# A change to a kernel

A Trainium2 kernel in raw Bass. Each change is traced through the code before it is run; then its result is given, and at the end why.

## The inputs

From the reference program:

~~~python
D_MODEL = 1024
BATCH = 1
SEQ = 256
DEPTH = 1
GRID_W = 64
CTX_LEN = 256
CONV_W = 3
M_HEADS = 4
M_HEAD_DIM = 128
M_WIDTH = M_HEADS * M_HEAD_DIM
M_CHUNK = 64
A_HEADS = 4
A_SUB_DIM = 64
A_V_DIM = 2 * A_SUB_DIM
A_WIDTH = A_HEADS * A_V_DIM
Q_BLOCK = 128
ROPE_BASE = 10000.0
ROPE_FREQS = A_SUB_DIM // 4
S_HEADS = 8
S_HEAD_DIM = 64
S_WIDTH = S_HEADS * S_HEAD_DIM
S_GROUPS = 2
S_STATE = 128
S_CHUNK = 64
S_CONV_DIM = S_WIDTH + 2 * S_GROUPS * S_STATE
D_FF = 2816
N_BRANCH = 3
N_MOD = 6
IN_SPLITS = (2 * M_WIDTH, M_WIDTH, M_WIDTH, 4 * M_HEADS, A_WIDTH, A_WIDTH, A_WIDTH, S_WIDTH, S_CONV_DIM, 2 * S_HEADS, N_BRANCH * D_MODEL)
D_IN = sum(IN_SPLITS)
NORM_EPS = 1e-6
DEPTH_2 = 2
EPS = 1e-6
DN_QK_HEADS = 8
DN_V_HEADS = 16
DN_HEAD_DIM = 128
DN_REP = DN_V_HEADS // DN_QK_HEADS
DN_KEY_W = DN_QK_HEADS * DN_HEAD_DIM
DN_VAL_W = DN_V_HEADS * DN_HEAD_DIM
DN_CONV_W = 2 * DN_KEY_W + DN_VAL_W
DN_IN_W = DN_CONV_W + DN_VAL_W + 4 * DN_V_HEADS
DN_CONV = 5
DN_CHUNK = 64
def setup_inputs(seed=0):
    out = dict(first_inputs(seed))
    for name, value in second_inputs(seed + 1).items():
        if name != "x":
            out[name + "_2"] = value
    return out
def setup_inputs(seed=0):
    import zlib
    import numpy as np
    out = dict(_drawn_inputs(seed))
    spreads = {}
    factors = {'norm1_g': 3.078,
     'norm2_g': 2.901,
     'm_conv_b': 8.0,
     'm_igate_b': 50.567,
     'm_norm_g': 7.459,
     'a_qnorm_g': 8.0,
     'a_knorm_g': 8.0,
     'a_lambda': 5.462,
     'a_subln_g': 5.267,
     's_conv_b': 7.396,
     's_d': 51.117,
     's_norm_g': 4.965,
     'norm1_g_2': 6.471,
     'norm2_g_2': 33.559,
     'final_g_2': 7.35,
     'dn_norm_g_2': 8.0,
     'att_qn_g_2': 8.0,
     'att_kn_g_2': 8.0}
    for name, (base, spread) in spreads.items():
        noise = np.random.default_rng([zlib.crc32(name.encode()), seed]).standard_normal(out[name].shape)
        drawn = base * np.exp(spread * noise) if base else spread * noise
        out[name] = jnp.asarray(drawn.astype(out[name].dtype))
    for name, factor in factors.items():
        out[name] = (out[name] * factor).astype(out[name].dtype)
    return out
~~~

## The kernel

This version passes the check below. Parts that the changes do not touch are left out, as marked.

~~~python
import itertools
import math
from contextlib import ExitStack
import numpy as np
import concourse.bass as bass
from concourse import mybir
F32 = mybir.dt.float32
U32 = mybir.dt.uint32
ALU = mybir.AluOpType
ACT = mybir.ActivationFunctionType
AX = mybir.AxisListType.X
D = 1024
# ... lines 13 to 42 left out
class Steps:
    def __init__(self, sems, name, by=1):
        self.sems, self.name, self.by = sems, name, by
# ... lines 46 to 49 left out
    def sem(self, key):
        return self.sems(self.name + "_" + stage(key))
    def up(self, *key):
# ... lines 53 to 60 left out
        return self.sem(key[0]), self.by
# ... lines 62 to 64 left out
    def of(self, *key):
        if self.counting:
            return None, 0
        at = self.table[key]
        return at if isinstance(at, tuple) else (self.sem(key[0]), at)
class Engine:
    def __init__(self, e, steps):
        self.e, self.steps, self.known = e, steps, {}
    def wait_ge(self, sem, n):
        if n > self.known.get(id(sem), 0):
            self.known[id(sem)] = n
            self.e.wait_ge(sem, n)
    def __call__(self):
        if self.steps.last:
            self.wait_ge(*self.steps.last)
        return self.e
# ... lines 81 to 89 left out
        self.aps, self.table = aps, {}
# ... lines 91 to 103 left out
class Ring:
    def __init__(self, aps, sems):
        self.aps, self.sems, self.end = aps, sems, {}
        self.reset()
    def reset(self):
        self.used, self.loaded = 0, 0
        self.count = [0] * len(self.aps)
        self.seen = [0] * len(self.aps)
    def use(self, p, kt, w):
        i = self.used % len(self.aps)
        self.seen[i] += 16
        p.wait_ge(self.sems[i], self.seen[i])
        self.used += 1
        return self.aps[i][:, 0:kt * w].rearrange("p (k n) -> p k n", k=kt)
    def done(self, *free, back=1):
        self.end[self.used - back] = free
    def lend(self):
        self.used += 1
        return self.used - 1
    def load(self, s, src, kt, w):
        i = self.loaded % len(self.aps)
        for f in self.end.get(self.loaded - len(self.aps), ()):
            s.wait_ge(*f)
        self.count[i] += 16
        self.loaded += 1
        s.e.dma_start(self.aps[i][:, 0:kt * w], src).then_inc(self.sems[i], 16)
    def skip(self):
        self.loaded += 1
# ... lines 132 to 158 left out
def weave_lag(gens, each=None, lag=1):
    live, gens, n = [], list(gens), 0
    while gens or live:
        if gens and n % lag == 0:
            live.append(gens.pop(0))
        n += 1
        for g in list(live):
            try:
                next(g)
            except StopIteration:
                live.remove(g)
        if each:
            each()
# ... lines 172 to 181 left out
def run(gen):
    for _ in gen:
        pass
class Kernel:
    def __init__(self, nc, I, out, stop=99):
        self.nc, self.I, self.out, self.stop = nc, I, out, stop
        self.ctx = ExitStack()
        made = {}
        def sems(name):
            if name not in made:
                made[name] = self.ctx.enter_context(nc.semaphore(name))
            return made[name]
        self.P, self.V, self.A, self.G = (Steps(sems, n) for n in ("pe", "dve", "act", "pool"))
        self.D = Steps(sems, "dma", 16)
# ... lines 196 to 200 left out
        slots = [self.alloc(4096) for _ in range(4)]
        self.rings = [Ring(slots[0:3], [sems(f"early{i}") for i in range(3)]),
                      Ring(slots, [sems(f"ring{i}") for i in range(4)])]
        self.rows_ring = Ring([slots[3][:, 0:2048], slots[3][:, 2048:4096]], [sems(f"wrow{i}") for i in range(2)])
        self.ring = self.rings[0]
        self.sems = sems
        self.memory()
    def alloc(self, n):
# ... lines 209 to 217 left out
    def row(self, name):
        o, l = RO[name]
        return self.rows[:, o:o + l]
    def memory(self):
        self.cols, self.rows = self.alloc(NCOL), self.alloc(NROW)
# ... lines 223 to 238 left out
    def all_done(self, e, stage):
        for S in (self.P, self.V, self.A, self.G):
            if S is not e.steps and (stage + ".end",) in S.table:
                e.wait_ge(*S.of(stage + ".end"))
    def sp_setup(self, s):
        I, D = self.I, self.D
        s.e.dma_start(self.cols, I["cols"]).then_inc(*D.up("cols.in", 0))
        s.e.dma_start(self.rows, I["rows"].to_broadcast([128, NROW])).then_inc(*D.up("rows.in", 0))
        s.e.dma_start(self.x[:, 0:2, :], I["ctx"][0].rearrange("(t p) n -> p t n", p=128)).then_inc(*D.up("ctx.in", 0))
        s.e.dma_start(self.x[:, 2:4, :], I["x"][0].rearrange("(t p) n -> p t n", p=128)).then_inc(*D.up("x.in", 0))
    def pool_setup(self, g):
        g.wait_ge(*self.D.of("cols.in", 0))
        g.wait_ge(*self.D.of("rows.in", 0))
# ... lines 252 to 258 left out
    def ready(self, e):
        e.wait_ge(*self.D.of("cols.in", 0))
        e.wait_ge(*self.D.of("rows.in", 0))
# ... lines 262 to 267 left out
    def pe_mod(self, p):
        def second(n):
            p.wait_ge(*self.A.of("mod.row", n))
# ... lines 271 to 274 left out
            t.then_inc(*self.P.up("mod.tr", n))
            self.banks.give(("mod.tr", n), self.V.of("mod.M", n))
        p.wait_ge(*self.A.of("set.cs", 0))
        for n in range(4):
            ch = self.ring.use(p, 8, 512)
            b = self.banks.take(p, "mod.mm", n)
            mm(p, b[0:2, :], [(self.cs[:, k, 0:2], ch[:, k, :]) for k in range(8)]).then_inc(*self.P.up("mod.mm", n))
# ... lines 282 to 287 left out
    def act_mod(self, a):
        for n in range(4):
            a.wait_ge(*self.P.of("mod.mm", n))
            if n > 1:
                a.wait_ge(*self.P.of("mod.tr", n - 2))
            act(a, self.mrow[n % 2][0:2, :], self.banks.at("mod.mm", n)[0:2, :], ACT.Copy
                ).then_inc(*self.A.up("mod.row", n))
    def dve_mod(self, v):
        for n in range(4):
            v.wait_ge(*self.P.of("mod.tr", n))
            v().tensor_tensor(self.M[0][:, 4 * n:4 * n + 4, :],
                              self.banks.at("mod.tr", n)[:, 0:8].rearrange("p (a b) -> p a b", b=2),
# ... lines 300 to 307 stand in the diff
        for r in range(lo, hi):
            s.e.dma_start(self.crow[r], self.I["crow"][r:r + 1, :].to_broadcast([128, 1024])
                          ).then_inc(*self.D.up("crow.in", r))
    def act_crow(self, a, lo, hi):
        for r in range(lo, hi):
            a.wait_ge(*self.D.of("crow.in", hi - 1))
            act(a, self.crow[r], self.crow[r], ACT.Silu).then_inc(*self.A.up("crow.silu", r))
    def dve_dots(self, v):
        V = self.V
        for n, (m, j0, conds) in enumerate(self.DOTS):
            w = self.rows_ring.use(v, 2, 1024)
            for j in range(2):
                for c, r in conds:
                    v.wait_ge(*self.A.of("crow.silu", r))
                    last = j == 1 and (c, r) == conds[-1]
                    v().tensor_tensor_reduce(self.spare, w[:, j, :], self.crow[r], 1.0, 0.0, ALU.mult, ALU.add,
                                             self.M[m][:, j0 + j, c:c + 1]
                                             ).then_inc(*(V.up("mod.dot", n) if last else V.up("mod.d")))
                    if last:
                        self.rows_ring.done(V.of("mod.dot", n))
                    if last and j0 == 46:
                        self.dve_bias(v, m)
                    yield
    def dve_bias(self, v, m):
        M, b = self.M[m], self.col(("b_mod", "ada_b0", "ada_b1")[m])
        for c, (lo, hi) in enumerate((((16, 48), (0, 0)), ((0, 48), (0, 48)), ((0, 48), (0, 16)))[m]):
            if hi:
                v().tensor_tensor(M[:, lo:hi, c], M[:, lo:hi, c], b[:, lo:hi], ALU.add).then_inc(*self.V.up("mod.b"))
# ... lines 336 to 350 left out
    def dve_norm(self, v, key, m, x, tiles, gname, M, shift, scale, hT):
        V, ab, nc = self.V, m["ab"], 2 if 0 in tiles else 1
# ... lines 353 to 357 left out
        for k in range(8):
            v.wait_ge(*self.P.of(key + ".tr", k))
            b = self.banks.at(key + ".tr", k)
            for lo, c in ((0, 1), (2, 0)):
                if lo in tiles:
# ... lines 363 to 365 left out
                    t.then_inc(*(V.up(key + ".hT", k) if lo == 2 or 2 not in tiles else V.up(key + ".hTc")))
# ... lines 367 to 415 left out
        for half in range(2):
# ... lines 417 to 422 left out
        for half in range(2):
# ... lines 424 to 435 left out
    def dve_transposes(self, v, key, dst, n, every=False):
# ... lines 437 to 457 left out
        V = self.V
# ... lines 459 to 469 left out
        V = self.V
# ... lines 471 to 501 left out
        P, V, A = self.P, self.V, self.A
# ... lines 503 to 524 left out
        P, V, A = self.P, self.V, self.A
# ... lines 526 to 562 left out
    def act_mgates(self, a, m):
        for d in range(2):
# ... lines 565 to 568 left out
            Fr = m["rows"][d]["Fr"]
# ... lines 570 to 573 left out
    def sp_mproj(self, s, rows):
        W = self.I["w_in"]
        self.ring.load(s, self.I["w_gate"], 8, 32)
        for c in range(4):
            self.ring.load(s, W[c], 8, 512)
            if c == 1:
# ... lines 580 to 595 stand in the diff
        ch = self.ring.use(p, 8, 32)
        b = self.banks.take(p, "mg.G")
        mm(p, b[0:32, :], [(ch[:, k, :], hT[:, k, :]) for k in range(8)]).then_inc(*P.up("mg.G", 0))
        self.ring.done(P.of("mg.G", 0))
        self.banks.give(("mg.G",), V.of("mg.G", 0))
        side = self.pe_mgates(p, m)
        for c, s in ((0, LAT), (1, ALL)):
            ch = self.ring.use(p, 8, 512)
            for _ in self.pe_channels(p, "ml.p", ch, hT, range(4), s, lambda j: V.of("ml.conv", j), 4 * c):
                next(side, None)
            self.ring.done(P.of("ml.p", 4 * c + 3))
        for name, tiles in (("v", (0, 1, 2, 3)), ("o", (2, 3))):
            ch = self.ring.use(p, 8, 512)
# ... lines 609 to 613 left out
        P, V, A = self.P, self.V, self.A
# ... lines 615 to 626 left out
        for _ in range(6):
# ... lines 628 to 632 left out
        P, V, A = self.P, self.V, self.A
# ... lines 634 to 646 left out
    def pe_mhead(self, p, m, n):
        P, V, A, w = self.P, self.V, self.A, n % 3
        i, h = divmod(n, 4)
        p.wait_ge(*A.of("ml.qk", 7))
        b = self.banks.take(p, "mh.qk", n)
        p.e.matmul(b, m["qT"][:, h, 128 * i:128 * i + 128], m["kT"][:, h, :], start=True, stop=True
                   ).then_inc(*P.up("mh.qk", n))
        self.banks.give(("mh.qk", n), V.of("mh.w1", n))
        for d in range(2):
            p.wait_ge(*V.of("mg.col", d))
            b = self.banks.take(p, "mh.a", n, d)
            p.e.matmul(b, self.ident[0:4, h:h + 1].to_broadcast([4, 128]), m["rows"][d]["ar"], start=True, stop=True
                       ).then_inc(*P.up("mh.a", n, d))
            self.banks.give(("mh.a", n, d), V.of("mh.d", n, d))
        yield
        yield
        p.wait_ge(*V.of("mh.w", n))
        b = self.banks.take(p, "mh.tr", n)
        for j in range(4):
            t = p.e.transpose(b[:, H4[j]], m["E"][w][0][:, H4[j]], self.ident)
        t.then_inc(*P.up("mh.tr", n))
        self.banks.give(("mh.tr", n), A.of("mh.wT", n))
        yield
        p.wait_ge(*A.of("mh.wT", n))
        p.wait_ge(*A.of("ml.v", 3))
        b = self.banks.take(p, "mh.y", n)
        mm(p, b[:, 0:128], [(m["PT"][w][:, j, :], m["v"][:, j, H4[h]]) for j in range(4)]).then_inc(*P.up("mh.y", n))
        self.banks.give(("mh.y", n), V.of("mh.y", n))
    def dve_mhead(self, v, m, n):
        P, V, A, G, w = self.P, self.V, self.A, self.G, n % 3
# ... lines 677 to 701 left out
    def act_mhead(self, a, m, n):
        w = n % 3
        for d in range(2):
            E = m["E"][w][d]
            a.wait_ge(*self.V.of("mh.d", n, d))
            act(a, E, E, ACT.Exp).then_inc(*self.A.up("mh.e", n, d))
        yield
        yield
        a.wait_ge(*self.P.of("mh.tr", n))
        if n > 2:
            a.wait_ge(*self.P.of("mh.y", n - 3))
        act(a, m["PT"][w], heads(self.banks.at("mh.tr", n), 4), ACT.Copy).then_inc(*self.A.up("mh.wT", n))
        yield
# ... lines 715 to 729 left out
        V, P = self.V, self.P
# ... lines 731 to 773 left out
        P, V, A = self.P, self.V, self.A
# ... lines 775 to 798 left out
    def dve_sgates(self, v, m):
        P, V, A = self.P, self.V, self.A
        s1, s2 = m["s1"], m["s2"]
        for d in range(2):
# ... lines 803 to 824 left out
            for n in range(2):
                seq, run = self.seen_from(d, n), None
                for j in reversed(seq):
                    if run is None:
# ... lines 829 to 831 left out
                        run = e["run"][n]
                        t = v().tensor_copy(run, tot[:, j:j + 1])
                    else:
                        ts(v, w[:, H4[j]], c[:, H4[j]], run, None, ALU.add, None).then_inc(*V.up("sg.wc"))
                        t = v().tensor_tensor(run, run, tot[:, j:j + 1], ALU.add)
                    t.then_inc(*(V.up("sg.run", d, n) if j == seq[0] else V.up("sg.runj")))
# ... lines 838 to 848 left out
    def act_sgates(self, a, m):
        A, V = self.A, self.V
        for d in range(2):
# ... lines 852 to 858 left out
            for n in range(2):
                a.wait_ge(*V.of("sg.run", d, n))
# ... lines 861 to 865 left out
                yield
# ... lines 867 to 876 stand in the diff
        ch = self.ring.use(p, 8, 512)
        for _ in self.pe_tokens(p, "sp.z", ch, hT, (2, 3), 512, lambda i: A.of("sp.z", i)):
            next(side, None)
        self.ring.done(P.of("sp.z", 3))
        free = lambda j: V.of("sp.conv", j)
        ch = self.ring.use(p, 8, 512)
        for _ in self.pe_channels(p, "sp.p", ch, hT, range(4), ALL, free):
            next(side, None)
        self.ring.done(P.of("sp.p", 3))
        ch = self.ring.use(p, 8, 512)
        for js, s in (((0, 1), ALL), ((2, 3), LAT)):
            for _ in self.pe_channels(p, "sp.p", ch, hT, js, s, free, 4):
                next(side, None)
        self.ring.done(P.of("sp.p", 7))
# ... lines 891 to 899 left out
        P, V, A = self.P, self.V, self.A
# ... lines 901 to 916 left out
        P, V, A = self.P, self.V, self.A
# ... lines 918 to 931 left out
    def pe_shead(self, p, m, i, h, by):
        P, V, A = self.P, self.V, self.A
        it, n = 2 + i, 8 * i + h
        for d in range(2):
            b = self.banks.take(p, "sh.s", n, d)
            p.e.matmul(b[:, 0:128], self.ident[0:8, h:h + 1].to_broadcast([8, 128]), m["d"][d]["S"][:, H4[it]],
                       start=True, stop=True).then_inc(*P.up("sh.s", n, d))
            self.banks.give(("sh.s", n, d), V.of("sh.d", n, d))
        yield
        yield
        p.wait_ge(*V.of("sh.w", n))
        p.e.matmul(by[:, 64 * h:64 * h + 64], m["E"][n % 3][2], m["xk"][:, it, 64 * h:64 * h + 64], start=True, stop=True
                   ).then_inc(*P.up("sh.y", n))
    def dve_shead(self, v, m, i, h):
        P, V, A, G = self.P, self.V, self.A, self.G
# ... lines 947 to 963 left out
    def act_shead(self, a, m, i, h):
        n = 8 * i + h
        for d in range(2):
            E = m["E"][n % 3][d]
            a.wait_ge(*self.V.of("sh.d", n, d))
            act(a, E, E, ACT.Exp).then_inc(*self.A.up("sh.e", n, d))
        yield
        yield
    def pool_shead(self, g, m, i, h):
        n = 8 * i + h
        for d in range(2):
# ... lines 975 to 977 left out
            g().affine_select(out=E, in_=E, compare_op=ALU.is_ge, fill=0.0, base=0, pattern=[[s, 128]],
# ... lines 979 to 985 stand in the diff
            p.wait_ge(*e)
        for i in range(2):
            by = self.banks.take(p, "so.by", i)
            for g in range(2):
                q = 2 * i + g
                b = self.banks.take(p, "so.cb", q)
                for j in range(4):
                    t = p.e.matmul(b[:, H4[j]], m["BT"][:, g, H4[j]], m["CT"][:, g, 128 * i:128 * i + 128],
                                   start=True, stop=True)
                t.then_inc(*P.up("so.cb", q))
                self.banks.give(("so.cb", q), A.of("so.cb", q))
                for d in range(2):
                    seq = self.seen_from(d, self.SORDER[d].index(2 + i) - 2)
                    bd = self.banks.take(p, "so.off", q, d)
                    for n, j in enumerate(seq):
                        p.wait_ge(*V.of("so.xw", q, d, n))
                        p.wait_ge(*A.of("so.cb", q))
# ... lines 1003 to 1009 stand in the diff
    def dve_sout(self, v, m, yT, each):
        P, V, A = self.P, self.V, self.A
# ... lines 1012 to 1014 left out
        for i in range(2):
            it = 2 + i
            for g in range(2):
# ... lines 1018 to 1038 left out
                weave_lag([self.dve_shead(v, m, i, 4 * g + hh) for hh in range(4)], each)
            v.wait_ge(*P.of("sh.y", 8 * i + 7))
            v().tensor_tensor(ys[:, i, :], ys[:, i, :], self.banks.at("so.by", i), ALU.add).then_inc(*V.up("so.yi", i))
# ... lines 1042 to 1044 left out
            v.wait_ge(*A.of("sp.z", 3))
            v().tensor_tensor(ys[:, i, :], ys[:, i, :], m["z"][:, i, :], ALU.mult).then_inc(*V.up("so.yz"))
# ... lines 1047 to 1053 stand in the diff
                q = 2 * i + g
                a.wait_ge(*P.of("so.cb", q))
# ... lines 1056 to 1062 stand in the diff
            for q in range(2):
                weave_lag([self.pool_shead(g, m, i, 4 * q + hh) for hh in range(4)])
# ... lines 1065 to 1074 left out
        r["PT"], r["sm"] = [self.a3(4, 128) for _ in range(3)], [self.alloc(8) for _ in range(3)]
        return r
# ... lines 1077 to 1087 stand in the diff
        lm = m["lm"][:, 0:128].rearrange("p (a c) -> p a c", a=2)
# ... lines 1089 to 1097 left out
        V = self.V
# ... lines 1099 to 1172 left out
        P, V, A, w = self.P, self.V, self.A, n % 3
# ... lines 1174 to 1199 left out
        P, V, A, w = self.P, self.V, self.A, n % 3
# ... lines 1201 to 1219 left out
        P, V, A, w = self.P, self.V, self.A, n % 3
# ... lines 1221 to 1249 left out
    def sp_gload(self, s, lo, hi):
        for c in range(lo, hi):
            self.ring.load(s, self.I["w_in"][10 + c], 8, 512)
    def sp_gstore(self, s, lo, hi):
        for n in range(lo, hi):
            c, i = divmod(n, 2)
            s.wait_ge(*self.A.of("mr.raw", n))
            s.e.dma_start(self.grest[:, i, 512 * c:512 * c + 512], self.gst[n % 2]
                          ).then_inc(*self.D.up(f"gout{'ab'[n % 2]}.out", n))
    def pe_gates(self, p):
        for c in range(6):
            ch = self.ring.use(p, 8, 512)
            for n, _ in enumerate(self.pe_tokens(p, f"mr.g{c}", ch, self.hT, (2, 3), 512,
                                                 lambda i: self.A.of("mr.raw", 2 * c + i - 2))):
                if n:
                    self.ring.done(self.P.of(f"mr.g{c}", 3))
                yield
    def act_gates_raw(self, a):
        for n in range(12):
            a.wait_ge(*self.P.of(f"mr.g{n // 2}", 2 + n % 2))
            if n > 1:
                a.wait_ge(*self.D.of(f"gout{'ab'[n % 2]}.out", n - 2))
            act(a, self.gst[n % 2], self.banks.at(f"mr.g{n // 2}", 2 + n % 2), ACT.Copy).then_inc(*self.A.up("mr.raw", n))
            yield
# ... lines 1274 to 1280 stand in the diff
        s.e.dma_start(m["sg"], self.grest).then_inc(*self.D.up("gback.in", 0))
# ... lines 1282 to 1288 stand in the diff
        P, V, A = self.P, self.V, self.A
        for half in range(2):
            for br in range(3):
                ch = self.ring.use(p, 4, 512)
                for i in range(2):
                    k_ = (half, br, i)
                    b = self.banks.take(p, "mr.b", *k_)
                    mm(p, b, [(yT[:, 4 * br + k, 128 * i:128 * i + 128], ch[:, k, :]) for k in range(4)]
                       ).then_inc(*P.up("mr.b", *k_))
                    self.banks.give(("mr.b", *k_), V.of("mr.m", *k_))
                self.ring.done(P.of("mr.b", half, br, 1))
# ... lines 1300 to 1303 left out
        for half in range(2):
# ... lines 1305 to 1314 left out
    def act_merge(self, a, m):
        A, P = self.A, self.P
        a.wait_ge(*self.D.of("gback.in", 0))
        for half in range(2):
            for br in range(3):
                s = m["sg"][:, :, 1024 * br + 512 * half:1024 * br + 512 * half + 512]
                act(a, s, s, ACT.Sigmoid).then_inc(*A.up("mr.g", half, br))
# ... lines 1322 to 1324 left out
    def dve_merge(self, v, m, some):
        P, V, A, x = self.P, self.V, self.A, self.x
        for half in range(2):
            for br in range(3):
                for i in range(2):
                    k_ = (half, br, i)
                    v.wait_ge(*P.of("mr.b", *k_))
                    v.wait_ge(*A.of("mr.g", half, br))
# ... lines 1333 to 1335 left out
                    v().tensor_tensor(m["tmp"] if br else dst, b, g_, ALU.mult).then_inc(*V.up("mr.m", *k_))
                    if br:
                        v().tensor_tensor(dst, dst, m["tmp"], ALU.add).then_inc(*V.up("mr.sum", *k_))
                some(4)
# ... lines 1340 to 1343 left out
        for half in range(2):
# ... lines 1345 to 1349 left out
                v().tensor_tensor(x[:, 2 + i, s], x[:, 2 + i, s], m["tmp"], ALU.add).then_inc(*V.up("mr.x"))
# ... lines 1351 to 1364 stand in the diff
        for c in range(11):
            ch = self.ring.use(p, 8, 512)
            run(self.pe_channels(p, "ff.up", ch, self.hT, range(4), LAT, lambda j: V.of("ff.conv", j), 4 * c))
            self.ring.done(P.of("ff.up", 4 * c + 3))
        bs = [self.banks.take(p, "ff.y", n) for n in range(4)]
        p.wait_ge(*V.of("ff.act", 21))
        for c in range(6):
            kt = 4 if c < 5 else 2
            ch = self.ring.use(p, kt, 1024)
# ... lines 1374 to 1379 left out
            self.ring.done(P.of("ff.y", c, 3))
        for n in range(4):
            self.banks.give(("ff.y", n), V.of("ff.yx", n))
    def dve_ffn(self, v, m, some):
        P, V, A, x = self.P, self.V, self.A, self.x
        self.dve_bcast(v, "ff", self.M[0][:, 40:48, 0], m["wide"])
        for j in range(44):
# ... lines 1387 to 1389 left out
            if j % 2:
                v.wait_ge(*A.of("ff.silu", j))
                v().tensor_tensor(m["act"][:, j // 2, :], acc[:, LAT], m["acc"][(j - 1) % 4][:, LAT], ALU.mult
                                  ).then_inc(*V.up("ff.act", j // 2))
                some(2)
        some(99)
        v.wait_ge(*A.of("ff.row", 1))
        for n in range(4):
            i, half = divmod(n, 2)
# ... lines 1399 to 1456 left out
        P, V, A, hT = self.P, self.V, self.A, self.hT
# ... lines 1458 to 1495 left out
        P, V, A, G = self.P, self.V, self.A, self.G
# ... lines 1497 to 1512 left out
        P, V, A, G = self.P, self.V, self.A, self.G
# ... lines 1514 to 1551 left out
        P, V, A, G = self.P, self.V, self.A, self.G
# ... lines 1553 to 1579 left out
        P, V, A, G = self.P, self.V, self.A, self.G
# ... lines 1581 to 1614 left out
        P, V, A = self.P, self.V, self.A
# ... lines 1616 to 1634 left out
        P, V, A = self.P, self.V, self.A
# ... lines 1636 to 1663 left out
        P, V, A, G = self.P, self.V, self.A, self.G
# ... lines 1665 to 1729 left out
        P, V, G = self.P, self.V, self.G
# ... lines 1731 to 1737 left out
        for _ in range(5):
            yield
    def dve_base(self, v, m, k):
        P, V, G = self.P, self.V, self.G
# ... lines 1742 to 1773 left out
        for _ in range(5):
            yield
    def pe_base(self, p, m, k):
# ... lines 1777 to 1780 left out
        p.e.matmul(b, m["block"], m["prod"][0], start=True, stop=True).then_inc(*self.P.up("in.ab", k))
# ... lines 1782 to 1786 left out
        P, V, A, G = self.P, self.V, self.A, self.G
# ... lines 1788 to 1822 left out
        P, V = self.P, self.V
# ... lines 1824 to 1859 left out
        for _ in range(4):
            yield
    def pool_inverse(self, g, m, k):
        P, V, G = self.P, self.V, self.G
        def block(l, d):
# ... lines 1865 to 1887 left out
        P, V, A, G = self.P, self.V, self.A, self.G
# ... lines 1889 to 1944 left out
        P, V, A, G = self.P, self.V, self.A, self.G
# ... lines 1946 to 2006 left out
        P, V, A = self.P, self.V, self.A
# ... lines 2008 to 2033 left out
        P, V, G = self.P, self.V, self.G
# ... lines 2035 to 2075 left out
        P, V, A = self.P, self.V, self.A
# ... lines 2077 to 2098 left out
        P, V, A, x = self.P, self.V, self.A, self.x
# ... lines 2100 to 2133 left out
    def mem_peer(self, layer, tiles):
# ... lines 2135 to 2158 left out
        r["uvsem"] = [self.sems(f"uv{layer}_{i}") for i in range(7)]
# ... lines 2160 to 2172 left out
    def act_query(self, a, m, k, c, lo, hi):
        t0 = m["t0"]
        for j in range(4):
            r = min(lo - t0, 1)
            a.wait_ge(*self.P.of(f"{k}.q{c}{r}", j))
            act(a, m["qry"][:, 4 * c + j, 128 * (lo - t0):128 * (hi - t0)],
                self.banks.at(f"{k}.q{c}{r}", j)[:, 128 * lo:128 * hi], ACT.Copy).then_inc(*self.A.up(k + ".q", c, r, j))
    def pe_select(self, p, m, k, n, wq):
        P, V, A, t0 = self.P, self.V, self.A, m["t0"]
# ... lines 2182 to 2198 left out
    def act_select(self, a, m, k, n):
        P, V, A, t0 = self.P, self.V, self.A, m["t0"]
# ... lines 2201 to 2208 left out
        for j in range(2):
            a.wait_ge(*P.of(k + ".h", n, j))
            if n > 1:
                a.wait_ge(*V.of(k + ".dot", n - 2, 127))
            act(a, m["ht"][n % 2][:, 512 * j:512 * j + 512], self.banks.at(k + ".h", n, j), ACT.Copy
                ).then_inc(*A.up(k + ".h", n, j))
    def act_gates(self, a, m, k, n):
        a.wait_ge(*self.V.of(k + ".g", n))
        act(a, m["gates"][n % 2], m["gates"][n % 2], ACT.Exp).then_inc(*self.A.up(k + ".g", n))
    SELECT = 16 * 3 + 1 + 2 + 8 * 3 + 2 * 4
    def dve_best16(self, v, m, k, a):
        V, s, top, tix = self.V, m["s16"][:, a, :], m["top"][:, a, :], m["tixu"][:, a, :]
# ... lines 2221 to 2228 left out
    def dve_select(self, v, m, k, n):
        P, V, A, G = self.P, self.V, self.A, self.G
# ... lines 2231 to 2239 left out
        for h in (0, 4):
            hh = slice(h, h + 4)
# ... lines 2242 to 2260 left out
        for c in range(2):
            for h in range(0, 8, 2):
                hh = slice(h, h + 2)
                v().tensor_tensor(c4[:, hh], bc(m["posf"][:, c, hh], 3, 16), iof[:, hh], ALU.is_equal
                                  ).then_inc(*V.up(k + ".i"))
                v().tensor_tensor(c4[:, hh], c4[:, hh], bc(i8[:, hh, c, :], 2, 16), ALU.mult).then_inc(*V.up(k + ".i"))
                red(v, ij[:, c, hh], c4[:, hh], ALU.add).then_inc(*V.up(k + ".i"))
# ... lines 2268 to 2279 left out
    def pe_peer(self, p, m, k):
        P, V, A, t0, nt = self.P, self.V, self.A, m["t0"], m["nt"]
# ... lines 2282 to 2290 left out
        for n in range(nt):
            by = [self.banks.take(p, k + ".y", n, half) for half in range(2)]
# ... lines 2293 to 2305 left out
    def pool_peer(self, g, m, k):
        P, V, G = self.P, self.V, self.G
        g().iota(m["iota"], pattern=[[1, 16]], base=0, channel_multiplier=0, allow_small_or_imprecise_dtypes=True
                 ).then_inc(*G.up(k + ".iota", 0))
        for n in range(m["nt"]):
            for ee in range(128):
                q = 128 * n + ee
                g.wait_ge(*V.of(k + ".idx", n))
                if q >= 7:
                    u, e = divmod(q - 7, 128)
                    g.wait_ge(*P.of(k + ".y", u, e))
                    g.wait_ge(*V.of(k + ".dot", u, e))
# ... lines 2318 to 2322 left out
    def dve_peer(self, v, m, k):
        P, V, A, t0, nt, M = self.P, self.V, self.A, m["t0"], m["nt"], self.M[1 + m["layer"]]
# ... lines 2325 to 2330 left out
        for n in range(nt):
            ahead = self.dve_select(v, m, k, n + 1) if n + 1 < nt else iter(())
            for ee in range(128):
# ... lines 2334 to 2339 left out
                v().tensor_tensor_reduce(self.spare, uv[:, 0:1024], m["ht"][n % 2], 1.0, 0.0, ALU.mult, ALU.add,
                                         m["acts"][:, ee:ee + 1]).then_inc(*V.up(k + ".dot", n, ee))
# ... lines 2342 to 2344 left out
                v().tensor_scalar(m["dg"][ee % 4], self.ident, m["coef"][n % 2][:, ee:ee + 1],
                                  m["gates"][n % 2][:, ee:ee + 1], ALU.mult, ALU.mult).then_inc(*V.up(k + ".dg", n, ee))
# ... lines 2347 to 2360 left out
    def act_peer(self, a, m, k):
        P, V, A, t0, nt = self.P, self.V, self.A, m["t0"], m["nt"]
# ... lines 2363 to 2369 left out
        for n in range(nt):
            for ee in range(128):
                if n + 1 < nt and ee == 8:
                    self.act_select(a, m, k, n + 1)
                a.wait_ge(*V.of(k + ".dot", n, ee))
# ... lines 2375 to 2399 left out
        for half in range(2):
            self.ring.load(s, self.I["att_wo"][half], 8, 512)
    def dve_rope2(self, v, key, m, x, nh, i):
        V, n = self.V, nh * 64
# ... lines 2404 to 2440 left out
        P, A, V = self.P, self.A, self.V
# ... lines 2442 to 2454 left out
        A, V = self.A, self.V
# ... lines 2456 to 2479 left out
        P, V, A, w = self.P, self.V, self.A, n % 3
# ... lines 2481 to 2504 left out
        P, V, A = self.P, self.V, self.A
# ... lines 2506 to 2518 left out
        P, V, A, w = self.P, self.V, self.A, n % 3
# ... lines 2520 to 2532 left out
        P, V = self.P, self.V
# ... lines 2534 to 2537 left out
        for half in range(2):
# ... lines 2539 to 2548 left out
        P, V, A, x = self.P, self.V, self.A, self.x
# ... lines 2550 to 2553 left out
        for half in range(2):
# ... lines 2555 to 2588 left out
        L = {}
# ... lines 2590 to 2618 left out
    def end(self, e, stage):
        e.steps.mark(stage + ".end")
    def after(self, e, stage):
        self.end(e, stage)
        self.all_done(e, stage)
# ... lines 2624 to 2641 stand in the diff
        self.sp_dnproj(s)
        self.all_done(s, "np")
        s.e.dma_start(L["dn"]["cm"], I["masks"]).then_inc(*D.up("masks.in", 0))
        xflat = self.x.rearrange("p t n -> p (t n)")
        s.e.dma_start(self.xrest, xflat).then_inc(*D.up("xrest.out", 0))
        for _ in range(3):
            ring.skip()
        ring.load(s, I["dn_w"][8], 8, 512)
        self.all_done(s, "re")
        s.wait_ge(*D.of("xrest.out", 0))
        s.e.dma_start(xflat, self.xrest).then_inc(*D.up("xback.in", 0))
        self.sp_dnout(s)
        if self.stop < 4:
            return
        self.sp_peer(s, L["q0"])
        for _ in range(3):
            ring.skip()
        if self.stop < 5:
            return
        self.sp_attn(s, L["a"])
        if self.stop < 6:
            return
        self.sp_peer(s, L["q1"])
        for _ in range(3):
            ring.skip()
        if self.stop < 7:
            return
        self.sp_final(s, L["fi"])
    def pe_program(self, p):
        L, P = self.L, self.P
        self.ring = self.rings[0]
        self.ready(p)
        self.pe_mod(p)
# ... lines 2675 to 2687 stand in the diff
        self.pe_dout(p, L["d"])
# ... lines 2689 to 2699 left out
        ring = self.all_slots()
# ... lines 2701 to 2724 left out
        weave_lag([self.pe_ahead(p, L["a"], n) for n in range(16)])
# ... lines 2726 to 2733 left out
    def all_slots(self):
        early, self.ring = self.rings
        for n in range(early.used - 3, early.used):
# ... lines 2737 to 2742 stand in the diff
                next(gen, None)
        return some
    def dve_program(self, v):
        L, V = self.L, self.V
# ... lines 2747 to 2750 left out
        some = self.several(self.dve_dots(v))
        m = L["m"]
        self.dve_mproj(v, m, some)
        weave_lag([self.dve_mhead(v, m, n) for n in range(8)])
# ... lines 2755 to 2806 left out
    def act_program(self, a):
        L, A, D, x = self.L, self.A, self.D, self.x
# ... lines 2809 to 2811 left out
        self.act_norm(a, "n1", L["n1"], x, [0, 1, 2, 3], [D.of(n, 0) for n in ("ctx.in", "ctx.in", "x.in", "x.in")])
# ... lines 2813 to 2826 stand in the diff
        self.act_dout(a, L["d"])
# ... lines 2828 to 2872 left out
    def pool_program(self, g):
        L, G = self.L, self.G
        self.pool_setup(g)
        m = L["m"]
        weave_lag([self.pool_mhead(g, m, n) for n in range(8)])
        self.after(g, "mo")
# ... lines 2879 to 2884 stand in the diff
        self.after(g, "n2")
# ... lines 2886 to 2906 left out
    def build(self):
        nc = self.nc
        self.xrest = nc.dram_tensor("x_rest", [128, 4096], F32, kind="Internal").ap()
# ... lines 2910 to 2916 stand in the diff
            S.counting = False
            S.reset()
        self.banks.reset()
        for r in self.rings + [self.rows_ring]:
            r.reset()
        block = self.ctx.enter_context(nc.Block())
        @block.tensor
        def _(e):
            self.pe_program(Engine(e, self.P))
        @block.vector
        def _(e):
            self.dve_program(Engine(e, self.V))
# ... lines 2929 to 2940 stand in the diff
    with k.ctx:
# ... lines 2942 to 2952 left out
def layout(i):
# ... lines 2954 to 2963 left out
    br = []
# ... lines 2965 to 2998 left out
    rows = dict(m_norm_g=f("m_norm_g"), a_qn=f("a_qnorm_g"), a_kn=f("a_knorm_g"), lam=f("a_lambda"),
# ... lines 3000 to 3031 left out
    arrays, I = {}, {}
    for name, a in o.items():
        arrays["in_" + name] = a
        I[name] = nc.dram_tensor("in_" + name, list(a.shape), F32, kind="ExternalInput").ap()
# ... lines 3036 to 3039 left out
~~~

## The check

Each version is built for the chip and then run in the instruction-level simulator with its race detector on. The run must end, and the outputs must be finite and agree with the reference within bounds. A version can fail by a data race, a semaphore race, a deadlock, NaN or inf, wrong values, a read of memory that it has not written, or a refusal by the build. The simulator fills memory that was never written with NaN and refuses most reads of bytes that still belong to an earlier tile. The race detector takes semaphore waits and drains, with what follows from them, as order. Queue order serves between TensorE's matmuls and transposes, except in the row-tile case below; on another engine it does not order a compute instruction's write after an earlier compute instruction's read, whatever the distance. It also counts as data races, when nothing orders them, two engines on one PSUM bank and 32-partition quadrant, reads included; two matmuls from different row tiles of one tiling mode into one bank and quadrant; and two Pool instructions in which different Q7 cores both read or both write the same 16 partitions, the cores being counted from each operand's start partition. A wait on an engine's compute instruction covers its earlier compute instructions. Most reads of SBUF or PSUM bytes last written under another tensor's name are refused, padding included.

## Change 1, to the kernel above

~~~diff
--- before.py
+++ after.py
@@ -300,8 +300,8 @@
                               bc(self.col("b_mod", 4 * n, 4), 2, 2), ALU.add).then_inc(*self.V.up("mod.M", n))
     DOTS = ([(0, 16 + 2 * c, ((0, 0),)) for c in range(16)] + [(1, 2 * c, ((0, 1), (1, 2))) for c in range(24)]
             + [(2, 2 * c, ((0, 1), (1, 2)) if c < 8 else ((0, 1),)) for c in range(24)])
-    def sp_dots(self, s):
-        for n in range(len(self.DOTS)):
+    def load_dots(self, s, lo, hi):
+        for n in range(lo, hi):
             self.rows_ring.load(s, self.I["w_rows"][n], 2, 1024)
             yield
     def sp_crow(self, s, lo, hi):
@@ -580,16 +580,7 @@
                 s.wait_ge(*self.V.of("n1.xn", 1))
                 self.sp_crow(s, 0, 1)
                 rows(2)
-            elif c == 2:
-                rows(4)
-        self.sp_gload(s, 0, 1)
-        rows(4)
-        self.sp_gload(s, 1, 2)
-        rows(6)
-        self.sp_gload(s, 2, 3)
-        for c in range(3, 6):
-            self.sp_gstore(s, 2 * c - 6, 2 * c - 4)
-            self.sp_gload(s, c, c + 1)
+        rows(14)
     def pe_mproj(self, p, m):
         P, V, A, hT = self.P, self.V, self.A, self.hT
         p.wait_ge(*V.of("n1.hT", 7))
@@ -867,10 +858,14 @@
     def sp_sproj(self, s, rows):
         for c in (7, 8, 9):
             self.ring.load(s, self.I["w_in"][c], 8, 512)
-            self.sp_gstore(s, 2 * c - 8, 2 * c - 6)
         self.all_done(s, "mo")
         self.sp_crow(s, 1, 3)
-        rows(4)
+        self.sp_gload(s, 0, 2)
+        rows(3)
+        for c in range(2, 6):
+            self.sp_gload(s, c, c + 1)
+            rows(1)
+            self.sp_gstore(s, 2 * c - 4, 2 * c - 2)
     def pe_sproj(self, p, m, Gm):
         P, V, A, hT = self.P, self.V, self.A, self.hT
         side = self.pe_sgates(p, m, Gm)
@@ -979,7 +974,7 @@
                               channel_multiplier=-s).then_inc(*self.G.up("sh.mask", n, d))
         yield
         yield
-    def pe_sout(self, p, m):
+    def pe_sout(self, p, m, each):
         P, V, A = self.P, self.V, self.A
         p.wait_ge(*A.of("sp.x", 7))
         for e in (A.of("sp.xk", 3), V.of("sp.xk", 2)):
@@ -1003,7 +998,7 @@
                         p.e.matmul(bd[:, 0:256], m["cb"][:, H4[j]], m["xw"][self.nth_xw(q, d, n) % 2], start=(n == 0),
                                    stop=(n == len(seq) - 1)).then_inc(*P.up("so.off", q, d, n))
                     self.banks.give(("so.off", q, d), V.of("so.dst", q, d))
-                weave_lag([self.pe_shead(p, m, i, 4 * g + hh, by) for hh in range(4)])
+                weave_lag([self.pe_shead(p, m, i, 4 * g + hh, by) for hh in range(4)], each)
             self.banks.give(("so.by", i), V.of("so.yi", i))
             p.wait_ge(*V.of("so.y", i))
             self.pe_transposes(p, f"so.t{i}", m["ys"][:, i, :], 4)
@@ -1047,7 +1042,7 @@
             self.dve_headnorm(v, f"so.hn{i}", heads(ys[:, i, :], 2), 2, 256, heads(self.row("s_norm_g"), 2),
                               heads(yd, 2), m["ss"]).then_inc(*V.up("so.y", i))
             self.dve_transposes(v, f"so.t{i}", yT[:, 8:12, 128 * i:128 * i + 128], 4)
-    def act_sout(self, a, m):
+    def act_sout(self, a, m, each):
         P, V, A = self.P, self.V, self.A
         for i in range(2):
             for g in range(2):
@@ -1056,7 +1051,7 @@
                 if q:
                     a.wait_ge(*V.of("sh.w", 4 * q - 1))
                 act(a, m["cb"], self.banks.at("so.cb", q), ACT.Copy).then_inc(*A.up("so.cb", q))
-                weave_lag([self.act_shead(a, m, i, 4 * g + hh) for hh in range(4)])
+                weave_lag([self.act_shead(a, m, i, 4 * g + hh) for hh in range(4)], each)
             self.act_headnorm(a, f"so.hn{i}", m["ss"], 256)
     def pool_sout(self, g, m):
         for i in range(2):
@@ -1077,11 +1072,12 @@
     def sp_dproj(self, s, m, rows):
         for c in (4, 5):
             self.ring.load(s, self.I["w_in"][c], 8, 512)
-            rows(2)
+            self.sp_gstore(s, 2 * c, 2 * c + 2)
+            rows(1)
         self.all_done(s, "so")
         s.e.dma_start(m["rope"], self.I["rope1"]).then_inc(*self.D.up("rope1.in", 0))
         self.ring.load(s, self.I["w_in"][6], 8, 512)
-        rows(3)
+        rows(2)
     def dve_lambda(self, v, m):
         V, l2 = self.V, m["l2"]
         lam = self.row("lam").rearrange("p (a b c) -> p a b c", a=2, b=2)
@@ -1274,7 +1270,7 @@
     def mem_merge(self):
         return dict(sg=self.a3(2, 3072), mg=self.a3(2, 1024), mt=self.a3(8, 256), tmp=self.alloc(512),
                     g1=self.alloc(1024), wide=self.mem_bcast())
-    def sp_merge(self, s, m, rows):
+    def sp_merge(self, s, m):
         self.all_done(s, "do")
         for k in (10, 11):
             s.wait_ge(*self.D.of(f"gout{'ab'[k % 2]}.out", k))
@@ -1282,7 +1278,6 @@
         for half in range(2):
             for br in range(3):
                 self.ring.load(s, self.I["w_branch"][br * 2 + half], 4, 512)
-                rows(2 if half + br == 0 else 1)
         for half in range(2):
             self.ring.load(s, self.I["w_out"][half], 8, 512)
     def pe_merge(self, p, m, yT):
@@ -1351,14 +1346,12 @@
     def mem_ffn(self):
         return dict(g2=self.alloc(1024), wide=self.mem_bcast(), act=self.a3(22, 256),
                     acc=[self.alloc(512) for _ in range(4)], tmp=self.alloc(512))
-    def sp_ffn(self, s, rows):
+    def sp_ffn(self, s):
         for c in range(11):
             self.ring.load(s, self.I["w_up"][c], 8, 512)
-            rows((0, 2, 1, 1, 1, 1, 1, 1, 1, 1, 1)[c])
         for c in range(6):
             kt = 4 if c < 5 else 2
             self.ring.load(s, self.I["w_down"][:, 4 * c:4 * c + kt, :].rearrange("p k n -> p (k n)"), kt, 1024)
-            rows((4, 5, 5, 5, 0, 0)[c])
     def pe_ffn(self, p, m):
         P, V = self.P, self.V
         self.pe_bcast(p, "ff", m["wide"])
@@ -2624,18 +2617,18 @@
     def sp_program(self, s):
         L, D, I = self.L, self.D, self.I
         self.ring = self.rings[0]
-        rows = self.several(self.sp_dots(s))
+        rows = self.several(self.load_dots(s, 0, 27))
         self.sp_setup(s)
         self.sp_mod(s)
         self.sp_mproj(s, rows)
         self.sp_sproj(s, rows)
         self.sp_dproj(s, L["d"], rows)
-        self.sp_merge(s, L["mr"], rows)
+        self.sp_merge(s, L["mr"])
         if self.stop < 2:
             return
         self.all_done(s, "n2")
         s.e.dma_start(self.x[:, 0:2, :], I["ctx_2"][0].rearrange("(t p) n -> p t n", p=128)).then_inc(*D.up("ctx2.in", 0))
-        self.sp_ffn(s, rows)
+        self.sp_ffn(s)
         if self.stop < 3:
             return
         ring = self.ring = self.rings[1]
@@ -2675,13 +2668,13 @@
         self.pe_norm(p, "n1", L["n1"], [0, 1, 2, 3])
         m = L["m"]
         self.pe_mproj(p, m)
-        gates = self.pe_gates(p)
-        weave_lag([self.pe_mhead(p, m, n) for n in range(8)], lambda: next(gates, None))
-        run(gates)
+        weave_lag([self.pe_mhead(p, m, n) for n in range(8)])
         self.pe_mout(p, m)
         self.after(p, "mo")
         self.pe_sproj(p, L["s"], m["Gm"])
-        self.pe_sout(p, L["s"])
+        gates = self.pe_gates(p)
+        self.pe_sout(p, L["s"], self.every(2, lambda: next(gates, None)))
+        run(gates)
         self.after(p, "so")
         self.pe_dproj(p, L["d"])
         weave_lag([self.pe_dhead(p, L["d"], n) for n in range(8)])
@@ -2737,6 +2730,13 @@
             self.ring.end[n % 3 - 4] = early.end[n]
         self.ring.end[-1] = (self.V.of("mod.dot", len(self.DOTS) - 1),)
         return self.ring
+    def every(self, k, f):
+        n = [0]
+        def each():
+            n[0] += 1
+            if n[0] % k == 0:
+                f()
+        return each
     def several(self, gen):
         def some(n=1):
             for _ in range(n):
@@ -2813,14 +2813,14 @@
         self.act_crow(a, 0, 1)
         m = L["m"]
         self.act_mproj(a, m)
-        gates = self.act_gates_raw(a)
-        weave_lag([self.act_mhead(a, m, n) for n in range(8)], lambda: next(gates, None))
-        run(gates)
+        weave_lag([self.act_mhead(a, m, n) for n in range(8)])
         self.act_mout(a, m)
         self.after(a, "mo")
         self.act_crow(a, 1, 3)
         self.act_sproj(a, L["s"])
-        self.act_sout(a, L["s"])
+        gates = self.act_gates_raw(a)
+        self.act_sout(a, L["s"], self.every(2, lambda: next(gates, None)))
+        run(gates)
         self.after(a, "so")
         self.act_dproj(a, L["d"])
         weave_lag([self.act_dhead(a, L["d"], n) for n in range(8)])
@@ -2879,6 +2879,7 @@
         self.pool_sout(g, L["s"])
         self.after(g, "so")
         self.after(g, "do")
+        self.load_dots(g, 27, len(self.DOTS))
         self.after(g, "mr")
         if self.stop < 3:
             return
@@ -2910,7 +2911,7 @@
         self.grest = nc.dram_tensor("gates_rest", [128, 2, 3072], F32, kind="Internal").ap()
         self.L = self.layout()
         programs = ((self.P, self.pe_program), (self.V, self.dve_program), (self.A, self.act_program),
-                    (self.G, self.pool_program), (self.D, self.sp_program))
+                    (self.D, self.sp_program), (self.G, self.pool_program))
         for steps, program in programs:
             program(Engine(Count(), steps))
         for S, _ in programs:
@@ -2929,12 +2930,12 @@
         @block.scalar
         def _(e):
             self.act_program(Engine(e, self.A))
+        @block.sync
+        def _(e):
+            self.sp_program(Engine(e, self.D))
         @block.gpsimd
         def _(e):
             self.pool_program(Engine(e, self.G))
-        @block.sync
-        def _(e):
-            self.sp_program(Engine(e, self.D))
 STOP = 99
 def build_program(nc, I, out):
     k = Kernel(nc, I, out, STOP)
~~~

### Trace

1. The diff, hunk by hunk.
 - `sp_dots` becomes `load_dots(s, lo, hi)`, with the range as a parameter. It touches `rows_ring` (two slots, semaphores `wrow0`, `wrow1`).
 - `sp_mproj`: gate loads and stores leave, and one `rows(14)` replaces the 4+4+6.
 - `sp_sproj`: gate stores leave the loop over 7, 8, 9. Gate loads 0 to 5, stores 0 to 7 and 3+4 rows follow the `crow` loads.
 - `pe_sout`, `act_sout`: a new `each` passed to `weave_lag`.
 - `sp_dproj`: stores 8 to 11, rows 1+1+2.
 - `sp_merge`, `sp_ffn`: row loads removed.
 - `sp_program`: the generator covers 0 to 27.
 - `pe_program`, `act_program`: the gate generators move from the mhead weave to sout.
 - `every(k, f)` is added.
 - `pool_program`: `self.load_dots(g, 27, len(self.DOTS))` between "do" and "mr".
 - `build`: SP is traced before Pool, in both the counting and the real pass.

2. Row loads on SP. `rows` is `several(...)`, one `next` per row. Calls in order: 2 and 14 in `sp_mproj` (n = 0..15), 3 in `sp_sproj` (16..18), four of 1 (19..22), then 1, 1, 2 in `sp_dproj` (23..26). The total is 27, which matches `load_dots(s, 0, 27)`. The old code also had 16 after mproj and 27 after dproj. The sum agrees.

3. Does the 14-row block hang SP? Load n waits on `mod.dot` n-2, so load 15 waits on dot 13. Dots 0 to 15 need only `crow.silu` 0, and `act_crow(a, 0, 1)` stands before `act_mproj`. `sp_crow(s, 0, 1)` precedes the rows. The weight chunk loads for c = 2 and 3 are now issued before the 14 rows, so PE is not starved of them. Where DVE spends its `some` calls inside `dve_mproj` is left out; all 16 rows were loaded within mproj before as well. No fault follows from the printed lines.

4. Ring order for weights. SP loads w_gate, 0..3, 7, 8, 9, gates 10..15, then 4, 5, 6. PE uses mproj's chunks, sproj's three, six from `pe_gates` in sout (with `run(gates)` finishing them), then dproj. The sequences agree, so each `use` meets the chunk meant for it. `self.ring.done(...)` in `pe_gates` follows the second token tile of each chunk, before the next `use`, so `back=1` names the right entry.

5. Gate stores. c = 2..5 in sproj gives `sp_gstore` on 0-2, 2-4, 4-6, 6-8; dproj gives 8-10 and 10-12. All twelve are covered once. ACT waits `gout{a,b}.out` n-2 before overwriting `gst[n % 2]`, and SP waits `mr.raw` n. Could SP block on a gate row ahead of the store ACT needs? SP's `rows(1)` for row 19 waits dot 17, which needs `crow.silu` 1 and 2. Those are issued by ACT before `act_sproj`, and DVE takes dots through `each` in sout. The finer interleave of DVE with PE is partly left out, so it stays a possibility of a stall only. `sp_merge` still waits for `gout` 10 and 11 before reading `grest`.

6. New interleaving on PE and ACT. `every(2, ...)` calls `next(gates, None)` every second weave tick on both engines, and `run(gates)` completes the rest. `pe_tokens` takes banks for the "mr.g" keys and frees them after `mr.raw`; `by` stays held until `so.yi`. The body of the bank allocator is left out, so the choice of bank cannot be shown. `hT` is still read by dproj after sout, so its contents last long enough for the gates.

7. The Pool loads. Do rows 27 to 63 get issued? The body printed in the first hunk is:
 `for n in range(lo, hi):` / `self.rows_ring.load(s, self.I["w_rows"][n], 2, 1024)` / `yield`.
 The context line `yield` remains, so `load_dots` is a generator function. On SP it is driven through `several`, which calls `next`. In `pool_program` the line is bare: `self.load_dots(g, 27, len(self.DOTS))`. There is no `run(...)`, no `for` and no assignment. Calling a generator function builds an object and executes none of its body. The object is dropped. So Pool emits no wait and no `dma_start`, in the counting pass and in the real pass alike.

8. What does DVE then meet? `len(DOTS)` is 16+24+24 = 64. `dve_dots` walks all 64, and each calls `self.rows_ring.use(v, 2, 1024)`, which adds 16 to `seen[i]` and waits on `sems[i]` for it. Slot 0 was loaded for n = 0, 2, ..., 26: 14 loads, `wrow0` ends at 224. Slot 1 was loaded for n = 1, 3, ..., 25: 13 loads, `wrow1` ends at 208. Dot 26 waits `wrow0` >= 224 and passes. Dot 27 has i = 1 and waits `wrow1` >= 14 × 16 = 224. The semaphore stays at 208. Nothing else increments it: the only load sites are `load_dots`, and the calls from `sp_merge` and `sp_ffn` are gone.

9. Is dot 27 really reached? `all_slots` reads `self.V.of("mod.dot", len(self.DOTS) - 1)`, so DVE's program emits dot 63, and `dve_ffn` still calls `some(2)` and `some(99)`. DVE's stream is unchanged, so the wait for dot 27 is in it. Python raises nothing at build time: the counting pass never looks up loads, and `use` computes `seen` without consulting `loaded`. The stalled DVE then starves PE, ACT and SP through `all_done` and the later stage ends.

10. Weighing. The placement of gates in sout raises questions of timing that the printed lines do not turn into a fault. The dropped generator is certain on every schedule: 37 row loads never exist, and VectorE waits for 224 on a semaphore that stops at 208. No wrong value can come of it, since the wait holds DVE before any unloaded row is read. The forecast is a hang.

Verdict before the run: it deadlocks (chance of passing: 2 in 100).

### Result

The version deadlocked.

~~~text
DeadlockException: Deadlock detected!
simulate(): machine quiescent with 40 timeline(s) still parked — deadlock:
  Core 0: DVE is stuck at I-11014 (EventSemaphore, just before kernel.py:323): wrow1 (Sem108) is 208 and must be >= 224. Everything found on this core that adds to it has run; SP I-27975 (DMACopy, kernel.py:129) is the last in program order.
  Core 0: PE is stuck at I-1105 (Matmult, kernel.py:140): dve_mr (Sem145) is 2 and must 
~~~

## Trying a fix

Steps 7 and 8 found it: DVE's message, wrow1 at 208 against 224, is dot 27, whose load the bare `load_dots` call in `pool_program` never issued. PE's cut line, dve_mr at 2, follows. The repair must drive the generator; no second bare generator call is printed.

~~~diff
--- before.py
+++ after.py
@@ -2880,5 +2880,5 @@
         self.after(g, "so")
         self.after(g, "do")
-        self.load_dots(g, 27, len(self.DOTS))
+        run(self.load_dots(g, 27, len(self.DOTS)))
         self.after(g, "mr")
         if self.stop < 3:
~~~

`run` issues loads 27 to 63 on Pool, each behind dot n - 2, and SP's trace leaves `loaded` at 27, so slots and counts continue. DVE's dve_mr at 2 places dot 27 after "do", so Pool is free to load. The new risks are `wrow0` and `wrow1` now fed by two queues and any Pool work needed before dot 61; a fault in later stages hidden by the hang is also possible. A pass is likely. Chance of passing: 85 in 100.

The patched version stopped with an error in the simulator.

~~~text
RuntimeError: Attempt to update semaphore #108 wrow1 in software dma but it must start at 0 and instead its value is 208
~~~

### A second try, on top of the first

The run shows that the first cause was right but the patch fell short: with the generator driven, Pool does reach a load, and the simulator refuses it. Loads 0 to 26 come from SP; those of odd n raise `wrow1` thirteen times, to 208. Load 27 is Pool's first, also slot 1, and `Ring.load` attaches the same `wrow1` to a software DMA, whose semaphore must start at 0. `wrow0`, at 224, would meet load 28 the same way. The Trainium skill's DMA page gives this rule too. The line behind it is the shared `self.rows_ring` in `load_dots`. The repair needs fresh semaphores for Pool's loads over the same two slots, DVE waiting on them from dot 27, and loads 27 and 28 still held behind dots 25 and 26.

~~~diff
--- before.py
+++ after.py
@@ -203,4 +203,5 @@
                       Ring(slots, [sems(f"ring{i}") for i in range(4)])]
         self.rows_ring = Ring([slots[3][:, 0:2048], slots[3][:, 2048:4096]], [sems(f"wrow{i}") for i in range(2)])
+        self.pool_rows = Ring([slots[3][:, 2048:4096], slots[3][:, 0:2048]], [sems(f"prow{i}") for i in range(2)])
         self.ring = self.rings[0]
         self.sems = sems
@@ -301,7 +302,9 @@
     DOTS = ([(0, 16 + 2 * c, ((0, 0),)) for c in range(16)] + [(1, 2 * c, ((0, 1), (1, 2))) for c in range(24)]
             + [(2, 2 * c, ((0, 1), (1, 2)) if c < 8 else ((0, 1),)) for c in range(24)])
+    def dots_ring(self, n):
+        return self.rows_ring if n < 27 else self.pool_rows
     def load_dots(self, s, lo, hi):
         for n in range(lo, hi):
-            self.rows_ring.load(s, self.I["w_rows"][n], 2, 1024)
+            self.dots_ring(n).load(s, self.I["w_rows"][n], 2, 1024)
             yield
     def sp_crow(self, s, lo, hi):
@@ -316,5 +319,5 @@
         V = self.V
         for n, (m, j0, conds) in enumerate(self.DOTS):
-            w = self.rows_ring.use(v, 2, 1024)
+            w = self.dots_ring(n).use(v, 2, 1024)
             for j in range(2):
                 for c, r in conds:
@@ -325,5 +328,5 @@
                                              ).then_inc(*(V.up("mod.dot", n) if last else V.up("mod.d")))
                     if last:
-                        self.rows_ring.done(V.of("mod.dot", n))
+                        self.dots_ring(n).done(V.of("mod.dot", n))
                     if last and j0 == 46:
                         self.dve_bias(v, m)
@@ -2880,4 +2883,6 @@
         self.after(g, "so")
         self.after(g, "do")
+        for i in (1, 2):
+            self.pool_rows.end[-i] = (self.V.of("mod.dot", 27 - i),)
         run(self.load_dots(g, 27, len(self.DOTS)))
         self.after(g, "mr")
@@ -2919,5 +2924,5 @@
             S.reset()
         self.banks.reset()
-        for r in self.rings + [self.rows_ring]:
+        for r in self.rings + [self.rows_ring, self.pool_rows]:
             r.reset()
         block = self.ctx.enter_context(nc.Block())
~~~

`prow0` and `prow1` start at 0 and only Pool raises them. The reversed slots put load 27 on slot 1, and `end[-2]` and `end[-1]` hold loads 27 and 28 behind dots 25 and 26; later ones follow `done`. SP's reuse of `slots[3]` still waits for dot 63. Two more semaphores, a left-out line that touches `rows_ring`, and later stages not yet reached remain as risks, all smaller than the case for a pass. Chance of passing: 86 in 100.

The patched version passed the check.

The passing run confirms that iterated Pool loads with their own semaphores close both faults; the patched version was not run on a chip. It cures them and keeps Pool's 37 loads, adding two semaphores and no order beyond slot reuse. Nothing of the change is given up. The split, 27, now stands in four printed places that have to agree; the semaphore could also have been chosen inside `Ring`. No run tested the `end` hunk alone. The page that the second try names words its rule for DMAs in general, as a semaphore that is 0 at its first DMA use; `wrow1` was 0 when SP first used it, so that Pool's first use counts on its own is taken from the simulator's refusal.

## Why change 1 failed

The rule that decides the hang is Python's, read from the code: a generator's body runs only when iterated.

The second fault's rule comes from the simulator's refusal: a semaphore that a software DMA updates has to start at 0 for it. A DMA issued from Pool is of that kind, and one issued from SP is not.

Before the change both were met: SP drove one generator for all 64 rows through `several`, so every row load ran, and each came from the same engine.

A chip would hang too on the version with the bare call: no printed instruction raises `wrow1` to the count that DVE awaits. The Trainium skill's hang-debugging page names unsatisfiable semaphore waits as a usual cause of kernel hangs.

The trace in hindsight. The forecast was right. Step 7 decided it by noticing that the bare call executes none of the body, and step 8 gave the count that the message shows. Step 9's route for the other engines, through `all_done` and the later stage ends, does not fit PE: the message reports it at a matmul, on a count of `dve_mr`, and with that count at 2 too few of the twelve `mr.m` are done to free banks for all twelve `mr.b`, so PE is still inside the merge. For ACT and SP the route stays unconfirmed, since the message is cut.

Step 1 noted that `load_dots` touches `wrow0` and `wrow1`, but no step asked whether Pool may raise semaphores that SP had already raised. The bare call, with which Pool emits no `dma_start`, hid that second fault until the first try.

Step 3's DVE spending in `dve_mproj`, step 5's stall doubt and step 6's bank choice rested on left-out lines. The deadlock's message already shows DVE past dot 26, and the pass of the patched version settles these doubts for the check: the moved gates bring no deadlock, race or wrong value there.

To carry over. When loads move from a generator driven by `next` to a direct call on another engine, check that the call is iterated, then compare the loads issued on each slot with the waits of the unchanged consumer, and check that the new engine's DMAs may raise the semaphores that the old engine's loads have already raised.
